# A change to a kernel

A Trainium2 kernel in raw Bass. Each change is traced through the code before it is run; then its result is given, and at the end why.

## The inputs

From the reference program:

~~~python
D_MODEL = 1024
BATCH = 1
SEQ = 256
DEPTH = 2
HEAD_DIM = 64
ROPE_THETA = 10000.0
EPS = 1e-6
F32 = jnp.float32
A_HEADS = 4
MOBA_BLOCK = 256
MOBA_TOPK = 3
MOBA_QCHUNK = 32
B_HEADS = 4
IDX_HEADS = 8
IDX_DIM = 64
DSA_TOPK_MAX = 256
DSA_QCHUNK = 64
C_HEADS = 4
C_VDIM = 2 * HEAD_DIM
DIFF_QCHUNK = 128
N_GROUPS = 4
EXPERTS_PER_GROUP = 8
N_EXPERTS = N_GROUPS * EXPERTS_PER_GROUP
EXPERT_TOPK = 2
D_EXPERT = 512
MOE_BLOCK = 256
A_W = A_HEADS * HEAD_DIM
B_W = B_HEADS * HEAD_DIM
C_QK_W = C_HEADS * HEAD_DIM
C_W = C_HEADS * C_VDIM
IN_SIZES = (A_W, A_W, A_W, B_W, B_W, B_W, IDX_HEADS * IDX_DIM, IDX_DIM, IDX_HEADS,
            C_QK_W, C_QK_W, C_QK_W, C_QK_W, C_W, D_MODEL, D_MODEL, D_MODEL)
D_IN = 3 * A_W + 3 * B_W + IDX_HEADS * IDX_DIM + IDX_DIM + IDX_HEADS + 4 * C_QK_W + C_W + 3 * D_MODEL
kernel_name = 'hybrid_moba_dsa_diffattn_hiermoe'
_drawn_inputs = setup_inputs
def setup_inputs(seed: int = 0) -> dict:
    key = jax.random.key(seed)
    ks = jax.random.split(key, 20)
    def nrm(k, shape, scale):
        return jax.random.normal(k, shape, F32) * scale
    return {
        'x': nrm(ks[0], (BATCH, SEQ, D_MODEL), 1.0),
        'norm_attn': 1.0 + nrm(ks[1], (DEPTH, D_MODEL), 0.02),
        'w_in': nrm(ks[2], (DEPTH, D_MODEL, D_IN), D_MODEL ** -0.5),
        'qk_gain': 1.0 + nrm(ks[3], (DEPTH, 6, HEAD_DIM), 0.02),
        'idx_k_gain': 1.0 + nrm(ks[4], (DEPTH, IDX_DIM), 0.02),
        'diff_lambda': nrm(ks[5], (DEPTH, 4, HEAD_DIM), 0.1),
        'diff_subln_gain': 1.0 + nrm(ks[6], (DEPTH, C_VDIM), 0.02),
        'w_proj_a': nrm(ks[7], (DEPTH, A_W, D_MODEL), A_W ** -0.5),
        'w_proj_b': nrm(ks[8], (DEPTH, B_W, D_MODEL), B_W ** -0.5),
        'w_proj_c': nrm(ks[9], (DEPTH, C_W, D_MODEL), C_W ** -0.5),
        'w_out': nrm(ks[10], (DEPTH, D_MODEL, D_MODEL), D_MODEL ** -0.5),
        'norm_ffn': 1.0 + nrm(ks[11], (DEPTH, D_MODEL), 0.02),
        'w_group': nrm(ks[12], (DEPTH, D_MODEL, N_GROUPS), D_MODEL ** -0.5),
        'b_group': nrm(ks[13], (DEPTH, N_GROUPS), 0.01),
        'w_router': nrm(ks[14], (DEPTH, D_MODEL, N_EXPERTS), D_MODEL ** -0.5),
        'b_router': nrm(ks[15], (DEPTH, N_EXPERTS), 0.01),
        'w_e_gate': nrm(ks[16], (DEPTH, N_EXPERTS, D_MODEL, D_EXPERT), D_MODEL ** -0.5),
        'w_e_up': nrm(ks[17], (DEPTH, N_EXPERTS, D_MODEL, D_EXPERT), D_MODEL ** -0.5),
        'w_e_down': nrm(ks[18], (DEPTH, N_EXPERTS, D_EXPERT, D_MODEL), D_EXPERT ** -0.5),
    }
def setup_inputs(seed=0):
    import zlib
    import numpy as np
    out = dict(_drawn_inputs(seed))
    spreads = {}
    factors = {'b_group': 8.101, 'b_router': 2.94}
    for name, (base, spread) in spreads.items():
        noise = np.random.default_rng([zlib.crc32(name.encode()), seed]).standard_normal(out[name].shape)
        drawn = base * np.exp(spread * noise) if base else spread * noise
        out[name] = jnp.asarray(drawn.astype(out[name].dtype))
    for name, factor in factors.items():
        out[name] = (out[name] * factor).astype(out[name].dtype)
    return out
~~~

## The kernel

This version passes the check below. Parts that the changes do not touch are left out, as marked.

~~~python
from contextlib import ExitStack
import concourse.bass as bass
from concourse import mybir
P = 128
T = 256
NT = T // P
D = 1024
KD = D // P
DEPTH = 2
HD = 64
EPS = 1e-6
SCALE = HD ** -0.5
NHEAD = 4
IDX_HEADS = 8
TOPK = min(256, T // 4)
CV = 2 * HD
# ... lines 17 to 19 left out
FE = 512
KF = FE // P
# ... lines 22 to 28 stand in the diff
QKV = GATES // W
MIX_RING = 4
MIX_SLABS = FULL + 1 + 4
QUARTERS = 4 * MIX_SLABS
QW = KD * W // 4
QBUFS = 4
LEAD = QBUFS - 1
# ... lines 36 to 41 stand in the diff
QA, VA, QB, VB, QI, KI, WI, Q1, K1, VC = 0, 512, 768, 1280, 1536, 2048, 2112, 2120, 2632, 3144
GROUPS = [
# ... lines 44 to 47 left out
    (Q1, 1, 8, 4, 17, 5),
# ... lines 49 to 55 stand in the diff
T_CHUNKS = 13
T_GROUP = [(0, 4), (4, 4), (8, 4), (12, 1), (0, 4), (4, 4)]
MAPS = [("idx", t, T_QI + 2 * g, None) for t in range(NT) for g in range(2)]
# ... lines 59 to 63 left out
UNIT_OF = {}
# ... lines 65 to 67 left out
UNITS = len(UNIT_OF)
V_OF = {"A": VA, "B": VB, "C2": VC}
O_OF = {"A": 0, "B": 256, "C2": 512}
def _order():
    steps = []
    def piece(*chunks):
        steps.extend(("quarter", 4 * s + 2 * half + i) for s, half in chunks for i in range(2))
    def step(*names):
        steps.extend(names)
# ... lines 77 to 80 left out
    piece((3, 0), (3, 1))
    step(("turn", 1))
    piece((4, 0), (4, 1))
# ... lines 84 to 101 stand in the diff
    step(("turn", 5), ("scores", 8))
    piece((10, 0))
    step(("scores", 9))
# ... lines 105 to 115 left out
def trunk(nc, x, norm_attn, w_in, qk_gain, idx_k_gain, diff_lambda, diff_subln_gain, w_proj_a,
          w_proj_b, w_proj_c, w_out, norm_ffn, w_group, b_group, w_router, b_router,
          w_e_gate, w_e_up, w_e_down, c_square, c_rope, c_causal, c_row, c_lam, out):
    F = mybir.dt.float32
    FR = mybir.dt.float32r
# ... lines 121 to 124 left out
    AX = mybir.AxisListType
    ctx = ExitStack()
    with ctx:
        def sb(name, shape, dt=F):
            return ctx.enter_context(nc.sbuf_tensor(name, shape, dt))
        def sem(name):
            return ctx.enter_context(nc.semaphore(name))
        ring = [sb(f"ring{k}", [P, KD * W]) for k in range(MIX_RING)]
        w_hi = nc.alloc_sbuf_tensor_at("w_hi", [P, QBUFS, QW], FR, offset=nc.sbuf_base)
# ... lines 134 to 155 stand in the diff
        causal = sb("causal", [P, NT, T])
        row = sb("row", [P, 72])
        iota64, limits = row[:, 0:64], row[:, 64:67]
        lamc = sb("lamc", [P, DEPTH, 2])
# ... lines 160 to 165 left out
        subln = sb("subln", [P, CV])
        eps = sb("eps", [P, 1])
# ... lines 168 to 170 left out
        hss = sb("hss", [P, NT, NSUM])
        hrt = sb("hrt", [P, NT, NSUM])
        hrs = sb("hrs", [P, NT, NSUM])
        wis = sb("wis", [P, NT, IDX_HEADS])
        m8 = sb("m8", [P, 8])
        mx = sb("mx", [P, 2, NHEAD])
# ... lines 177 to 185 stand in the diff
        lg = sb("lg", [P, NT, NR])
# ... lines 187 to 227 left out
        bank = [ctx.enter_context(nc.psum_tensor(f"bank{b}", [P, 512], F)) for b in range(8)]
# ... lines 229 to 231 left out
        slab_loaded = [sem(f"slab_loaded{k}") for k in range(RING)]
        slab_credit = sem("slab_credit")
# ... lines 234 to 242 left out
        lo_done = sem("lo_done")
        quarter_mm = sem("quarter_mm")
        in_mm = sem("in_mm")
        in_evac = sem("in_evac")
        sums_ready = sem("sums_ready")
        roots_ready = sem("roots_ready")
        rotated = sem("rotated")
        qkT_mm = sem("qkT_mm")
        qkT_act = sem("qkT_act")
        map_mm = sem("map_mm")
        relu_done = sem("relu_done")
# ... lines 254 to 259 left out
        probT_dve = sem("probT_dve")
# ... lines 261 to 266 stand in the diff
        oT_mm = sem("oT_mm")
        oT_hi = sem("oT_hi")
        oT_lo = sem("oT_lo")
        branch_used = sem("branch_used")
        mT_mm = sem("mT_mm")
        mT_hi = sem("mT_hi")
        mT_lo = sem("mT_lo")
# ... lines 274 to 283 left out
        pick_ready = sem("pick_ready")
# ... lines 285 to 308 left out
        def count_of(eng, passes):
            return eng.snap(passes, min_val=0, max_val=4 * DEPTH)
# ... lines 311 to 322 stand in the diff
        @block.sync
        def _(sp):
# ... lines 325 to 331 left out
            with sp.Fori(0, DEPTH) as L:
# ... lines 333 to 347 left out
                w_in_v = w_in[L, :, :].rearrange("(p c) n -> p c n", c=KD)
# ... lines 349 to 355 stand in the diff
                    if n < FULL:
                        sp.dma_start(slab, w_in_v[:, :, W * n:W * n + W]).then_inc(slab_loaded[k], 16)
                    elif n == FULL:
                        sp.dma_start(ring[k][:, 0:KD * TAIL].rearrange("q (c n) -> q c n", c=KD),
                                     w_in_v[:, :, FULL * W:D_IN]).then_inc(slab_loaded[k], 16)
                    elif n < FULL + 3:
                        h = n - FULL - 1
                        for w, a, b in ((w_proj_a, 0, 2), (w_proj_b, 2, 4), (w_proj_c, 4, 8)):
                            sp.dma_start(slab[:, a:b, :],
                                         w[L, :, :].rearrange("(c p) n -> p c n", p=P)[:, :, h * W:h * W + W]).then_inc(slab_loaded[k], 16)
                    else:
# ... lines 367 to 393 stand in the diff
            sp.dma_start(out_view, xres[:, :, :]).then_inc(stored, 16)
            sp.wait_ge(stored, 16)
        @block.tensor
        def _(pe):
# ... lines 398 to 400 left out
            with pe.Fori(0, DEPTH) as L:
# ... lines 402 to 416 left out
                def quarter(n):
# ... lines 418 to 420 left out
                    for t in range(NT):
# ... lines 422 to 425 left out
                        for c in range(2):
                            k = 2 * qc + c
                            mm = parts(bank[t][:, 0:w], n, h_hi[:, k, P * t:P * t + P], h_lo[:, k, P * t:P * t + P],
                                       w * c, w, k == 0, k == KD - 1)
                        if t == 0 and qc == 3:
# ... lines 431 to 438 stand in the diff
                            mm.then_inc(oT_mm, 1)
                turned = [0]
# ... lines 441 to 446 stand in the diff
                            src = ki2[:, t, :] if g == 3 else qkv[:, t, col:col + P]
# ... lines 448 to 456 stand in the diff
                        pe.wait_ge(relu_done, NIDX * L + NIDX)
# ... lines 458 to 502 left out
                def branch_quarter(n):
                    h, qc = (n - BRANCH0) // 4, n % 4
                    r = 3 * h + min(qc, 2)
                    pe.wait_ge(lo_done, QUARTERS * L + n + 1)
# ... lines 507 to 512 stand in the diff
                                       W * c, W, c == 0 and qc < 3, c == 1 and qc != 2)
                    mm.then_inc(quarter_mm, 1)
# ... lines 515 to 521 left out
                def out_quarter(n):
# ... lines 523 to 526 left out
                    for t in range(NT):
                        for h in range(2):
                            mm = parts(bank[4 + 2 * t + h][:, :], n, m_hi[:, t, k, :], m_lo[:, t, k, :], W * h, W, k == 0, k == KD - 1)
                        if t == 0 and k == KD - 1:
# ... lines 531 to 537 stand in the diff
                for n in range(BRANCH0 + 6, OUT0):
                    branch_quarter(n)
                out_quarter(OUT0)
# ... lines 541 to 559 left out
                nc.tensor.matmul(bank[5][:, 2 * NE:3 * NE], ones, chosen[:, 0, :], start=True, stop=False)
# ... lines 561 to 570 stand in the diff
                                                      start=t == 0, stop=t == NT - 1)
                            if c % 4 == 3:
# ... lines 573 to 585 stand in the diff
                            mm = nc.tensor.transpose(bank[6][:, P * t:P * t + P], pickw[:, t, :], ident)
                        mm.then_inc(pickwT_mm, 1)
                        pe.wait_ge(hid_ready, pairs + 1)
                        for c in range(KF):
                            mm = nc.tensor.transpose(bank[4 + c // 2][:, P * (c % 2):P * (c % 2) + P], hid[:, c, :], ident)
# ... lines 591 to 597 stand in the diff
                                pe.wait_ge(pickwT_ready, pairs + 1)
                            for c in range(KF):
                                if h == 0 and c == 2:
# ... lines 601 to 607 stand in the diff
                                        mm.then_inc(slab_credit, 1)
                        for h in range(2):
                            pe.wait_ge((y_act, y_dve)[h], pairs + 1)
                            for t in range(NT):
# ... lines 612 to 617 stand in the diff
            act.sem_inc(in_evac, NT)
            act.wait_ge(consts_in, 96)
# ... lines 620 to 626 stand in the diff
                            act.wait_ge(x_mixed, 4 * L + 2 * t + 2)
                        nc.scalar.activation(xs_flat[:, t, :], xres[:, t, :], ACT.Square, accum_out=ssq[:, t:t + 1]).then_inc(squared, 1)
                        act.wait_ge(squared, NT * (NORMS * L + n) + t + 1)
                        nc.scalar.activation(rt[:, t:t + 1], ssq[:, t:t + 1], ACT.Sqrt, bias=eps[:, 0:1], scale=1.0 / D).then_inc(rooted, 1)
                    act.wait_ge(rstd_ready, NORMS * L + n + 1)
# ... lines 632 to 646 stand in the diff
# ... lines 647 to 649 left out
                def chunk_out(s, t):
# ... lines 651 to 655 left out
                    src = bank[t]
                    if (s, t) == (11, 0):
                        wait_apart(act, rotated, NGROUPS * (L + 1))
                    if s < QKV:
                        nc.scalar.activation(qkv[:, t, W * s:W * s + w], src[:, 0:w], ACT.Copy).then_inc(in_evac, 1)
# ... lines 661 to 673 stand in the diff
                def turn(g):
# ... lines 675 to 680 left out
                def scores(m):
# ... lines 682 to 694 left out
                    for h in range(NHEAD):
                        p = sprob[m % 2][h][:, 0:nk]
                        mm = nc.scalar.activation(p, p, ACT.Exp, bias=nb[:, m % 2, h:h + 1],
                                                  scale=SCALE, accum_out=den[:, m % 2, h:h + 1])
                    mm.then_inc(exp_done, 1)
                def values(m):
                    kind, t, _, _ = MAPS[m]
# ... lines 702 to 729 stand in the diff
                act.wait_ge(edif_ready, L + 1)
                nc.scalar.activation(eexp[:, :], edif[:, :], ACT.Exp).then_inc(eexp_ready, 1)
                wait_apart(act, routed, L + 1)
                n_pass = act.value_load(npass[0:1, 0:1], min_val=1, max_val=4)
# ... lines 734 to 740 stand in the diff
                        act.wait_ge(hidT_mm, 2 * pairs + 1)
                        nc.scalar.activation(hidT[:, 0:2, :].rearrange("q c s -> q (c s)"), bank[4][:, 0:2 * P], ACT.Copy).then_inc(hidT_act, 1)
                        act.wait_ge(down_mm, pairs + 1)
# ... lines 744 to 758 left out
        def _(dve):
# ... lines 760 to 767 left out
            dve.sem_inc(x_dve, 1)
# ... lines 769 to 775 stand in the diff
                        dve.wait_ge(rooted, NT * (NORMS * L + n) + t + 1)
                        last = v.reciprocal(rstd[:, t:t + 1], rt[:, t:t + 1])
                    last.then_inc(rstd_ready, 1)
                    dve.drain()
                    v.tensor_scalar(xs[:, 1, :, :].rearrange("q c p -> q p c"), xres[:, 1, :].rearrange("q (p c) -> q p c", c=KD),
                                    rstd[:, 1:2], None, ALU.mult).then_inc(xs_dve, 1)
                    for t in range(NT):
                        for h in range(2):
                            dve.wait_ge(hT_mm, 4 * (NORMS * L + n) + 2 * t + h + 1)
                            src = bank[4 + 2 * t + h][:, :].rearrange("q (c s) -> q c s", c=4)
                            dst = (h_hi, hnT)[n][:, 4 * h:4 * h + 4, P * t:P * t + P]
                            last = v.tensor_tensor(dst, src, gain[:, 4 * h:4 * h + 4].unsqueeze(2).broadcast_to([P, 4, P]), ALU.mult)
                            if n == 0:
                                dve.drain()
                                for c in range(4):
                                    k = 4 * h + c
                                    last = v.scalar_tensor_tensor(out=h_lo[:, k, P * t:P * t + P], in0=src[:, c, :], scalar=gain[:, k:k + 1],
                                                                  in1=h_hi[:, k, P * t:P * t + P].bitcast(F), op0=ALU.mult, op1=ALU.subtract)
                            last.then_inc(hT_ready, 1)
# ... lines 795 to 803 left out
                for n in range(2):
                    v.tensor_tensor_reduce(xs_flat[:, n, 0:HD], dlam[:, 2 * n, :], dlam[:, 2 * n + 1, :], 1.0, 0.0, ALU.mult, ALU.add,
# ... lines 806 to 827 stand in the diff
# ... lines 828 to 843 left out
                    dve.sem_inc(rotated, 1)
                for g in range(4):
# ... lines 846 to 856 stand in the diff
                    nk = P * (t + 1)
                    dve.wait_ge(relu_done, NIDX * L + m + 1)
                    for h in range(NHEAD):
# ... lines 860 to 867 left out
                def select(t):
                    nk = P * (t + 1)
                    v.tensor_tensor(left[t][:, 0:nk], score[t][:, 0:nk], causal[:, t, 0:nk], ALU.add)
                    dve.drain()
                    for _ in range(TOPK // 8):
                        v.max(m8[:, :], left[t][:, 0:nk])
                        dve.drain()
                        v.match_replace(left[t][:, 0:nk], m8[:, :], left[t][:, 0:nk], TAKEN)
                        dve.drain()
                    v.tensor_scalar(picked[t][:, 0:nk], left[t][:, 0:nk], 2 * NEG, NEG, ALU.is_gt, ALU.mult)
                    dve.drain()
                    v.tensor_tensor(picked[t][:, 0:nk], picked[t][:, 0:nk], causal[:, t, 0:nk], ALU.add)
                    dve.drain()
# ... lines 881 to 899 left out
                def finish(m):
# ... lines 901 to 910 left out
                    sq = pairs_of_heads[m % 2].rearrange("q g (h k) -> q g h k", h=2)[:, :, :, 0:CV]
# ... lines 912 to 930 stand in the diff
                    if kind == "C2":
# ... lines 932 to 946 left out
# ... lines 947 to 969 stand in the diff
                            m = merged[:, t, W * h:W * h + W]
                            last = v.tensor_tensor(m, m, branch[:, t, :], ALU.add)
                    last.then_inc(branch_used, 1)
# ... lines 973 to 981 stand in the diff
                    else:
                        dve.wait_ge(quarter_mm, QUARTERS * (L + 1))
# ... lines 984 to 1060 left out
                with dve.Fori(0, n_pass) as ps:
                    one_hot(0)
                    with dve.Fori(0, PAIRS) as i:
                        pairs = dve.snap((p0 + ps) * PAIRS + i)
                        for h in range(2):
# ... lines 1066 to 1072 stand in the diff
                        dve.wait_ge(hidT_mm, 2 * pairs + 2)
# ... lines 1074 to 1080 stand in the diff
                    dve.drain()
                dve.sem_inc(smalls_free, 1)
# ... lines 1083 to 1110 left out
def kernel(**inputs):
# ... lines 1112 to 1121 left out
    for name, a in arrays.items():
        args.append(nc.dram_tensor(name, a.shape, _mybir.dt.from_np(a.dtype), kind="ExternalInput").ap())
    args.append(nc.dram_tensor("out", (1, T, D), _mybir.dt.float32, kind="ExternalOutput").ap())
# ... lines 1125 to 1127 left out
~~~

## The check

Each version is built for the chip and then run in the instruction-level simulator with its race detector on. The run must end, and the outputs must be finite and agree with the reference within bounds. A version can fail by a data race, a semaphore race, a deadlock, NaN or inf, wrong values, a read of memory that it has not written, or a refusal by the build. The simulator fills memory that was never written with NaN and refuses most reads of bytes that still belong to an earlier tile.

## Change 1, to the kernel above

~~~diff
--- before.py
+++ after.py
@@ -22,7 +22,7 @@
 NR = NG + NE
 D_IN = 6728
 GATES = D_IN - 3 * D
-RING = 6
+RING = 8
 W = 512
 FULL = D_IN // W
 TAIL = D_IN - FULL * W
@@ -36,6 +36,10 @@
 BRANCH0 = 4 * (FULL + 1)
 OUT0 = BRANCH0 + 8
 PAIRS = NE // 2
+PAIR_SLABS = 6
+BODY = 4
+BODIES = PAIRS // BODY
+ROUNDS = BODY * PAIR_SLABS // RING
 SLOTS = 64
 NEG = -1e30
 TAKEN = -3e38
@@ -49,7 +53,7 @@
     (K1, 1, 8, 5, 25, 6),
 ]
 NGROUPS = len(GROUPS)
-NORMED = [g for g, group in enumerate(GROUPS) if group[4] is not None]
+ROOTS = [0, 1, 3, 4]
 NSUM = 33
 NSETS = 8
 T_QA, T_KA, T_QB, T_KB, T_QI, T_KI, T_Q1, T_Q2, T_K1, T_K2 = 0, 2, 4, 6, 8, 12, 0, 2, 4, 6
@@ -84,18 +88,18 @@
     step(("turn", 2), ("roots", 3))
     piece((5, 0))
     step(("turn", 3), ("scores", 0), ("scores", 1), ("scores", 2), ("scores", 3))
-    piece((5, 1), (6, 0))
-    step(("scores", 4))
-    piece((6, 1))
+    piece((5, 1))
+    step(("lambda",), ("scores", 4))
+    piece((6, 0))
     step(("values", 4), ("scores", 5))
-    piece((7, 0))
+    piece((6, 1), (7, 0))
     step(("values", 5), ("scores", 6))
     piece((7, 1))
     step(("values", 6), ("scores", 7))
     piece((8, 0))
-    step(("values", 7), ("roots", 4))
+    step(("values", 7))
     piece((8, 1))
-    step(("roots", 5))
+    step(("roots", 4))
     piece((9, 0))
     step(("turn", 4))
     piece((9, 1))
@@ -134,22 +138,26 @@
         ring.append(sb("ring4", [P, KD * W]))
         w_lo = nc.alloc_sbuf_tensor_at("w_lo", [P, QBUFS, QW], FR, offset=nc.sbuf_base)
         ring.append(sb("ring5", [P, KD * W]))
+        ring.append(nc.alloc_sbuf_tensor_at("ring6", [P, KD * W], F, offset=nc.sbuf_base))
+        h_hi = sb("h_hi", [P, KD, T], FR)
+        h_lo = sb("h_lo", [P, KD, T], FR)
+        SPARE = NT * GATES - KD * W
+        ring.append(nc.alloc_sbuf_tensor_at("ring7", [P, KD * W], F, offset=nc.sbuf_base + 4 * SPARE))
         qkv = sb("qkv", [P, NT, GATES])
         gates = sb("gates", [P, NT, 3 * D])
         xres = sb("xres", [P, NT, D])
         m_lo = nc.alloc_sbuf_tensor_at("m_lo", [P, NT, KD, P], FR, offset=nc.sbuf_base)
         xs = sb("xs", [P, NT, KD, P])
         xs_flat = xs[:, :, :, :].rearrange("q t c p -> q t (c p)")
-        h_hi = sb("h_hi", [P, KD, T], FR)
-        h_lo = sb("h_lo", [P, KD, T], FR)
         m_hi = nc.alloc_sbuf_tensor_at("m_hi", [P, NT, KD, P], FR, offset=nc.sbuf_base)
         qkT = sb("qkT", [P, T_CHUNKS, T])
         gcos = gates[:, :, 2048:2560].rearrange("q t (g d) -> q t g d", g=NSETS)
         gsin = gates[:, :, 2560:3072].rearrange("q t (g d) -> q t g d", g=NSETS)
         gain_b = gates[:, 1, 1600:1600 + 7 * HD].rearrange("q (g d) -> q g d", g=7)
-        merged = qkv[:, :, 0:D]
-        branch = qkv[:, :, D:D + W]
-        hnT = qkv[:, 0, 3 * W:3 * W + KD * T].rearrange("q (c t) -> q c t", c=KD)
+        qkv_flat = qkv[:, :, :].rearrange("q t n -> q (t n)")
+        merged = qkv_flat[:, 0:2 * D].rearrange("q (t n) -> q t n", t=NT)
+        branch = qkv_flat[:, 2 * D:2 * D + 2 * W].rearrange("q (t n) -> q t n", t=NT)
+        hnT = qkv_flat[:, 0:KD * T].rearrange("q (c t) -> q c t", c=KD)
         square = sb("square", [P, 3, P])
         ident, tri, ones = square[:, 0, :], square[:, 1, :], square[:, 2, :]
         rope = sb("rope", [P, 2, NT, HD])
@@ -177,9 +185,9 @@
         nb = sb("nb", [P, 2, NHEAD])
         den = sb("den", [P, 2, NHEAD])
         rden = sb("rden", [P, 2, NHEAD])
-        oss = sb("oss", [P, NHEAD])
-        ort = sb("ort", [P, NHEAD])
-        ors = sb("ors", [P, NHEAD])
+        oss = sb("oss", [P, NT, NHEAD])
+        ort = sb("ort", [P, NT, NHEAD])
+        ors = sb("ors", [P, NT, NHEAD])
         ldot = sb("ldot", [P, 2])
         lexp = sb("lexp", [P, 2])
         nlam = sb("nlam", [P, 1])
@@ -261,6 +269,7 @@
         pv_mm = sem("pv_mm")
         o_ready = sem("o_ready")
         oss_ready = sem("oss_ready")
+        heads_ready = sem("heads_ready")
         ort_ready = sem("ort_ready")
         ldot_ready = sem("ldot_ready")
         lexp_ready = sem("lexp_ready")
@@ -311,12 +320,14 @@
         def wait_apart(eng, signal, value):
             eng.wait_ge(signal, value)
             eng.sem_inc(past_wait, 1)
-        MIX_LOADS = (6, 6, 5, 5, 0, 0)
+        MIX_LOADS = (5, 5, 6, 6, 0, 0, 0, 0)
         def slot_of(n):
-            return (n + 2) % MIX_RING
-        def wait_mix_slab(eng, n, L, pairs0):
+            return n % MIX_RING
+        def pair_slab(j, k):
+            return (PAIR_SLABS * j + k) % RING, (PAIR_SLABS * j + k) // RING
+        def wait_mix_slab(eng, n, L, p0):
             eng.wait_ge(slab_loaded[slot_of(n)],
-                        16 * (MIX_LOADS[slot_of(n)] * L + pairs0 + n // MIX_RING + 1 + (2 if n >= FULL + 1 and slot_of(n) < 2 else 0)))
+                        16 * (MIX_LOADS[slot_of(n)] * L + BODIES * ROUNDS * p0 + n // MIX_RING + 1 + (2 if n // 2 == (FULL + 1) // 2 else 0)))
         def score_bank(m):
             return 6 if m in (1, 3) else 2
         block = ctx.enter_context(nc.Block())
@@ -349,7 +360,7 @@
                 for n in range(MIX_SLABS):
                     k = slot_of(n)
                     if n < MIX_RING:
-                        sp.wait_ge(slab_credit, 6 * pairs0 + k + 1)
+                        sp.wait_ge(slab_credit, PAIR_SLABS * pairs0 + k + 1)
                     else:
                         sp.wait_ge(lo_done, QUARTERS * L + 4 * (n - MIX_RING + 1))
                     slab = ring[k][:, :].rearrange("q (c n) -> q c n", c=KD)
@@ -367,27 +378,30 @@
                         h = n - FULL - 3
                         sp.dma_start(ring[k][:, :].rearrange("q (c n) -> q c n", c=4),
                                      w_out[L, D // 2 * h:D // 2 * h + D // 2, :].rearrange("(c p) n -> p c n", p=P)).then_inc(slab_loaded[k], 16)
-                def load_expert(k, i):
+                def load_expert(pair, j, k):
                     w = (w_e_gate, w_e_up, w_e_down)[k // 2]
-                    sp.dma_start(ring[k][:, :], w[L, 2 * i + k % 2, :, :].rearrange("(p c) n -> p (c n)", p=P)).then_inc(slab_loaded[k], 16)
-                def load_pair(pairs, i):
-                    for k in range(RING):
-                        sp.wait_ge(slab_credit, 6 * pairs + k + 1)
-                        load_expert(k, i)
-                for k in range(MIX_RING):
-                    sp.wait_ge(lo_done, QUARTERS * L + 4 * (MIX_SLABS - MIX_RING + k + 1))
-                    load_expert(k, 0)
-                for k in range(MIX_RING, RING):
-                    sp.wait_ge(quarter_mm, QUARTERS * (L + 1))
-                    load_expert(k, 0)
-                with sp.Fori(1, PAIRS) as i:
-                    load_pair(pairs0 + i, i)
+                    slot = pair_slab(j, k)[0]
+                    sp.dma_start(ring[slot][:, :], w[L, 2 * pair + k % 2, :, :].rearrange("(p c) n -> p (c n)", p=P)).then_inc(slab_loaded[slot], 16)
+                def load_body(pairs, b, first=0):
+                    for n in range(first, BODY * PAIR_SLABS):
+                        sp.wait_ge(slab_credit, PAIR_SLABS * (pairs + BODY * b) + n + 1)
+                        load_expert(BODY * b + n // PAIR_SLABS, n // PAIR_SLABS, n % PAIR_SLABS)
+                for slot, signal, value in ((7, oT_mm, 4 * (L + 1)),
+                                            (2, lo_done, QUARTERS * L + OUT0 - 4), (3, lo_done, QUARTERS * L + OUT0),
+                                            (6, quarter_mm, QUARTERS * L + OUT0),
+                                            (0, lo_done, QUARTERS * L + OUT0 + 4), (1, lo_done, QUARTERS * (L + 1)),
+                                            (4, quarter_mm, QUARTERS * (L + 1)), (5, quarter_mm, QUARTERS * (L + 1))):
+                    wait_apart(sp, signal, value)
+                    load_expert(slot // PAIR_SLABS, slot // PAIR_SLABS, slot % PAIR_SLABS)
+                load_body(pairs0, 0, RING)
+                with sp.Fori(1, BODIES) as b:
+                    load_body(pairs0, b)
                 wait_apart(sp, routed, L + 1)
                 n = sp.value_load(npass[0:1, 0:1], min_val=1, max_val=4)
                 with sp.If(n > 1):
                     with sp.Fori(1, n) as more:
-                        with sp.Fori(0, PAIRS) as i:
-                            load_pair(pairs0 + more * PAIRS + i, i)
+                        with sp.Fori(0, BODIES) as b:
+                            load_body(pairs0 + more * PAIRS, b)
                 sp.reg_add(passes, passes, n)
             sp.wait_ge(x_act, DEPTH)
             sp.wait_ge(x_dve, DEPTH + 1)
@@ -431,8 +445,8 @@
                             mm.then_inc(in_mm, 1)
                     mm.then_inc(quarter_mm, 1)
                 def heads():
-                    pe.wait_ge(o_ready, UNITS * (L + 1))
-                    for t in range(NT):
+                    for t in range(NT):
+                        pe.wait_ge(heads_ready, NT * L + t + 1)
                         for h in range(2):
                             for j in range(4):
                                 mm = nc.tensor.transpose(bank[4 + 2 * t + h][:, P * j:P * j + P], xs[:, t, 4 * h + j, :], ident)
@@ -441,6 +455,8 @@
                 def turn(g):
                     pe.wait_ge(rotated, NGROUPS * L + g + 1)
                     k0, nk = T_GROUP[g]
+                    if turned[0]:
+                        pe.wait_ge(qkT_act, (NGROUPS * NT) * L + turned[0])
                     for t in range(NT):
                         for j in range(nk):
                             col = GROUPS[g][0] + P * j
@@ -448,9 +464,9 @@
                             mm = nc.tensor.transpose(bank[4 + t][:, P * j:P * j + P], src, ident)
                         mm.then_inc(qkT_mm, 1)
                     turned[0] += NT
-                    pe.wait_ge(qkT_act, NGROUPS * NT * L + turned[0])
                 def scores(m):
                     kind, t, tq, tk = MAPS[m]
+                    pe.wait_ge(qkT_act, NGROUPS * NT * L + turned[0])
                     if 2 <= m < NIDX:
                         pe.wait_ge(relu_done, NIDX * L + m - 1)
                     elif m == NIDX:
@@ -507,6 +523,8 @@
                     if r >= 2 and qc < 3:
                         pe.wait_ge(branch_used, 6 * L + r - 1)
                     for t in range(NT):
+                        if n == BRANCH0:
+                            pe.wait_ge(oT_lo, 4 * L + 2 * t + 2)
                         for c in range(2):
                             k = 2 * qc + c
                             mm = parts(bank[2 * (r % 2) + t][:, :], n, h_hi[:, k, P * t:P * t + P], h_lo[:, k, P * t:P * t + P],
@@ -531,7 +549,6 @@
                             mm.then_inc(out_mm, 1)
                     mm.then_inc(quarter_mm, 1)
                 pe.wait_ge(in_evac, NT * ((FULL + 1) * (L + 1)) + NT)
-                pe.wait_ge(oT_lo, 4 * (L + 1))
                 for n in range(BRANCH0, BRANCH0 + 6):
                     branch_quarter(n)
                 turn_merged(0)
@@ -561,10 +578,13 @@
                 nc.tensor.matmul(bank[5][:, 2 * NE:3 * NE], ones, chosen[:, 1, :], start=False, stop=True).then_inc(rank_mm, 1)
                 wait_apart(pe, routed, L + 1)
                 n_pass = pe.value_load(npass[0:1, 0:1], min_val=1, max_val=4)
-                with pe.Fori(0, n_pass) as ps:
-                    with pe.Fori(0, PAIRS) as i:
-                        pairs = pe.snap((p0 + ps) * PAIRS + i)
-                        pe.wait_ge(pick_ready, (p0 + ps) * (PAIRS + 1) + i + 1)
+                def pair_steps(ps, b, j, pairs):
+                        def loaded(k):
+                            slot, times = pair_slab(j, k)
+                            pe.wait_ge(slab_loaded[slot], 16 * (MIX_LOADS[slot] * (L + 1) + ROUNDS * (BODIES * (p0 + ps) + b) + times + 1))
+                        def slab(k):
+                            return ring[pair_slab(j, k)[0]]
+                        pe.wait_ge(pick_ready, (p0 + ps) * (PAIRS + 1) + BODY * b + j + 1)
                         for c in range(KD):
                             for t in range(NT):
                                 mm = nc.tensor.matmul(bank[6 + c // 4][:, P * (c % 4):P * (c % 4) + P], xs[:, t, c, :], pick[:, t, :],
@@ -573,13 +593,13 @@
                                 mm.then_inc(gather_mm, 1)
                         for m in range(2):
                             for k in (2 * m, 2 * m + 1):
-                                pe.wait_ge(slab_loaded[k], 16 * (MIX_LOADS[k] * (L + 1) + pairs + 1))
+                                loaded(k)
                             for c in range(KD):
                                 if m == 0 and c % 4 == 0:
                                     pe.wait_ge(xgT_ready, 2 * pairs + c // 4 + 1)
                                 for e in range(2):
                                     mm = nc.tensor.matmul(bank[4 + m][SLOTS * e:SLOTS * e + SLOTS, :], xgT[:, c, SLOTS * e:SLOTS * e + SLOTS],
-                                                          ring[2 * m + e][:, W * c:W * c + W], start=c == 0, stop=c == KD - 1)
+                                                          slab(2 * m + e)[:, W * c:W * c + W], start=c == 0, stop=c == KD - 1)
                                     if c == KD - 1:
                                         mm.then_inc(slab_credit, 1)
                         for t in range(NT):
@@ -591,7 +611,7 @@
                             if c % 2 == 1:
                                 mm.then_inc(hidT_mm, 1)
                         for k in (4, 5):
-                            pe.wait_ge(slab_loaded[k], 16 * (pairs + 1))
+                            loaded(k)
                         pe.wait_ge(hidT_act, pairs + 1)
                         for h in range(2):
                             if h == 1:
@@ -601,7 +621,7 @@
                                     pe.wait_ge(hidT_dve, pairs + 1)
                                 for e in range(2):
                                     mm = nc.tensor.matmul(bank[7 - h][SLOTS * e:SLOTS * e + SLOTS, :], hidT[:, c, SLOTS * e:SLOTS * e + SLOTS],
-                                                          ring[4 + e][:, D * c + W * h:D * c + W * h + W], start=c == 0, stop=c == KF - 1)
+                                                          slab(4 + e)[:, D * c + W * h:D * c + W * h + W], start=c == 0, stop=c == KF - 1)
                                     if c == KF - 1 and h == 0 and e == 1:
                                         mm.then_inc(down_mm, 1)
                                     if c == KF - 1 and h == 1:
@@ -612,6 +632,10 @@
                                 mm = nc.tensor.matmul(bank[2 * t + h][:, :], pickwT[:, t, :], ysb[:, W * h:W * h + W],
                                                       start=False, stop=True, skip_group_check=True)
                         mm.then_inc(combined, 1)
+                with pe.Fori(0, n_pass) as ps:
+                    with pe.Fori(0, BODIES) as b:
+                        for j in range(BODY):
+                            pair_steps(ps, b, j, pe.snap((p0 + ps) * PAIRS + BODY * b + j))
                 pe.reg_add(passes, passes, n_pass)
         @block.scalar
         def _(act):
@@ -620,7 +644,6 @@
             passes = counter(act, "act")
             with act.Fori(0, DEPTH) as L:
                 p0 = count_of(act, passes)
-                pairs0 = p0 * PAIRS
                 def norm(n):
                     for t in range(NT):
                         if n == 1:
@@ -632,15 +655,15 @@
                     nc.scalar.activation(xs[:, 0, :, :].rearrange("q c p -> q p c"), xres[:, 0, :].rearrange("q (p c) -> q p c", c=KD),
                                          ACT.Copy, scale=rstd[:, 0:1]).then_inc(xs_act, 1)
                 def split_hi(n):
-                    wait_mix_slab(act, n // 4, L, pairs0)
+                    wait_mix_slab(act, n // 4, L, p0)
                     if n >= QBUFS:
                         act.wait_ge(quarter_mm, QUARTERS * L + n - QBUFS + 1)
                     w = QW if n // 4 != FULL else 2 * TAIL
                     nc.scalar.activation(w_hi[:, n % QBUFS, 0:w], ring[slot_of(n // 4)][:, w * (n % 4):w * (n % 4) + w], ACT.Copy).then_inc(hi_done, 1)
                 act.wait_ge(x_dve, L + 1)
+                norm(0)
                 for n in range(LEAD):
                     split_hi(n)
-                norm(0)
                 def quarter(n):
                     if n + LEAD < QUARTERS:
                         split_hi(n + LEAD)
@@ -661,13 +684,13 @@
                     elif s == QKV:
                         v = GATES - QKV * W
                         nc.scalar.activation(qkv[:, t, W * s:GATES], src[:, 0:v], ACT.Copy)
-                        nc.scalar.activation(gates[:, t, 0:W - v], src[:, v:W], ACT.Sigmoid).then_inc(in_evac, 1)
+                        nc.scalar.activation(gates[:, t, 0:W - v], src[:, v:W], ACT.Tanh, scale=0.5).then_inc(in_evac, 1)
                     else:
-                        nc.scalar.activation(gates[:, t, W * s - GATES:W * s - GATES + w], src[:, 0:w], ACT.Sigmoid).then_inc(in_evac, 1)
+                        nc.scalar.activation(gates[:, t, W * s - GATES:W * s - GATES + w], src[:, 0:w], ACT.Tanh, scale=0.5).then_inc(in_evac, 1)
                 def roots(g):
                     _, sets, per, _, h0, _ = GROUPS[g]
-                    nh = sets * per
-                    act.wait_ge(sums_ready, len(NORMED) * L + NORMED.index(g) + 1)
+                    nh = sets * per if g < 4 else NSUM - h0
+                    act.wait_ge(sums_ready, len(ROOTS) * L + ROOTS.index(g) + 1)
                     nc.scalar.activation(hrt[:, :, h0:h0 + nh], hss[:, :, h0:h0 + nh], ACT.Sqrt,
                                          bias=eps[:, 0:1], scale=1.0 / HD).then_inc(roots_ready, 1)
                 turned = [0]
@@ -702,28 +725,31 @@
                     u = UNIT_OF[m]
                     act.wait_ge(probT_mm, 9 * L + (3 * u) // 2 + 1)
                     nc.scalar.activation(probT[u][:, 0, :, :].rearrange("q h t -> q (h t)"), bank[4][:, :], ACT.Copy).then_inc(probT_act, 1)
-                    if kind == "C2":
-                        act.wait_ge(oss_ready, 2 * L + t + 1)
-                        nc.scalar.activation(ort[:, :], oss[:, :], ACT.Sqrt, bias=eps[:, 0:1], scale=1.0 / CV).then_inc(ort_ready, 1)
+                    if (kind, t) == ("C2", NT - 1):
+                        act.wait_ge(oss_ready, NT * (L + 1))
+                        nc.scalar.activation(ort[:, :, :], oss[:, :, :], ACT.Sqrt, bias=eps[:, 0:1], scale=1.0 / CV).then_inc(ort_ready, 1)
                 def heads():
                     pass
-                act.wait_ge(ldot_ready, L + 1)
-                nc.scalar.activation(lexp[:, :], ldot[:, :], ACT.Exp).then_inc(lexp_ready, 1)
+                def exp_lambda():
+                    act.wait_ge(ldot_ready, L + 1)
+                    nc.scalar.activation(lexp[:, :], ldot[:, :], ACT.Exp).then_inc(lexp_ready, 1)
                 for what, *which in ORDER:
-                    {"quarter": quarter, "roots": roots, "turn": turn, "scores": scores, "values": values, "heads": heads}[what](*which)
-                def out_hi(signal_in, value, dst, src, signal_out):
+                    {"quarter": quarter, "roots": roots, "turn": turn, "scores": scores, "values": values, "lambda": exp_lambda, "heads": heads}[what](*which)
+                def out_hi(signal_in, value, dst, src, scale, signal_out):
                     act.wait_ge(signal_in, value)
-                    nc.scalar.activation(dst, src[:, :].rearrange("q (j s) -> q j s", j=4), ACT.Copy).then_inc(signal_out, 1)
+                    nc.scalar.activation(dst, src[:, :].rearrange("q (j s) -> q j s", j=4), ACT.Copy, scale=scale).then_inc(signal_out, 1)
                 for t in range(NT):
+                    if t == 1:
+                        split_hi(BRANCH0 + LEAD)
                     for h in range(2):
-                        out_hi(oT_mm, 4 * L + 2 * t + h + 1, h_hi[:, 4 * h:4 * h + 4, P * t:P * t + P], bank[4 + 2 * t + h], oT_hi)
+                        out_hi(oT_mm, 4 * L + 2 * t + h + 1, h_hi[:, 4 * h:4 * h + 4, P * t:P * t + P], bank[4 + 2 * t + h], 1.0, oT_hi)
                 for n in range(BRANCH0, QUARTERS):
-                    if n + LEAD < QUARTERS:
+                    if BRANCH0 < n < QUARTERS - LEAD:
                         split_hi(n + LEAD)
                     if n in (BRANCH0 + 5, OUT0 + 1):
                         h = (n - BRANCH0) // 8
                         for t in range(NT):
-                            out_hi(mT_mm, 4 * L + 2 * h + t + 1, m_hi[:, t, 4 * h:4 * h + 4, :], bank[(6, 0)[h] + t], mT_hi)
+                            out_hi(mT_mm, 4 * L + 2 * h + t + 1, m_hi[:, t, 4 * h:4 * h + 4, :], bank[(6, 0)[h] + t], 0.5, mT_hi)
                 norm(1)
                 act.wait_ge(gsub_ready, L + 1)
                 nc.scalar.activation(gexp[:, :, :], gsub[:, :, :], ACT.Exp).then_inc(gexp_ready, 1)
@@ -734,7 +760,7 @@
                 with act.Fori(0, n_pass) as ps:
                     with act.Fori(0, PAIRS) as i:
                         pairs = act.snap((p0 + ps) * PAIRS + i)
-                        act.wait_ge(slab_credit, 6 * (pairs0 + ps * PAIRS + i) + RING + 2)
+                        act.wait_ge(slab_credit, PAIR_SLABS * pairs + RING + 2)
                         nc.scalar.activation(sg, bank[4][:, :], ACT.Silu).then_inc(silu_done, 1)
                         act.wait_ge(pickwT_mm, pairs + 1)
                         nc.scalar.activation(pickwT.rearrange("q t s -> q (t s)"), bank[6][:, 0:T], ACT.Copy).then_inc(pickwT_ready, 1)
@@ -769,7 +795,6 @@
             passes = counter(dve, "dve")
             with dve.Fori(0, DEPTH) as L:
                 p0 = count_of(dve, passes)
-                pairs0 = p0 * PAIRS
                 dve.wait_ge(smalls_in, 16 * SMALLS * (L + 1))
                 def norm(n, gain):
                     for t in range(NT):
@@ -806,22 +831,32 @@
                                            ldot[:, n:n + 1])
                 dve.drain()
                 dve.sem_inc(ldot_ready, 1)
+                def sum_squares(g):
+                    col, sets, per, _, h0, _ = GROUPS[g]
+                    nh = sets * per
+                    w = HD * nh
+                    for t in range(NT):
+                        v.tensor_tensor(xs_flat[:, t, W:W + w], qkv[:, t, col:col + w], qkv[:, t, col:col + w], ALU.mult)
+                    dve.drain()
+                    for t in range(NT):
+                        v.tensor_reduce(hss[:, t, h0:h0 + nh], xs_flat[:, t, W:W + w].rearrange("q (h d) -> q h d", h=nh), AX.X, ALU.add)
+                    dve.drain()
                 def rotate(g):
                     col, sets, per, set0, h0, last = GROUPS[g]
                     nh = sets * per
                     w = HD * nh
                     wait_apart(dve, in_evac, NT * ((FULL + 1) * L + last + 1) + NT)
                     if h0 is not None:
-                        for t in range(NT):
-                            v.tensor_tensor(xs_flat[:, t, W:W + w], qkv[:, t, col:col + w], qkv[:, t, col:col + w], ALU.mult)
-                        dve.drain()
-                        for t in range(NT):
-                            v.tensor_reduce(hss[:, t, h0:h0 + nh], xs_flat[:, t, W:W + w].rearrange("q (h d) -> q h d", h=nh), AX.X, ALU.add)
-                        dve.drain()
-                        dve.sem_inc(sums_ready, 1)
-                        dve.wait_ge(roots_ready, len(NORMED) * L + NORMED.index(g) + 1)
-                        v.reciprocal(hrs[:, :, h0:h0 + nh], hrt[:, :, h0:h0 + nh])
-                        dve.drain()
+                        if g != 5:
+                            sum_squares(g)
+                            if g == 4:
+                                wait_apart(dve, in_evac, NT * ((FULL + 1) * L + GROUPS[5][5] + 1) + NT)
+                                sum_squares(5)
+                            dve.sem_inc(sums_ready, 1)
+                            nr = nh if g < 4 else NSUM - h0
+                            dve.wait_ge(roots_ready, len(ROOTS) * L + ROOTS.index(g) + 1)
+                            v.reciprocal(hrs[:, :, h0:h0 + nr], hrt[:, :, h0:h0 + nr])
+                            dve.drain()
                         for t in range(NT):
                             q = qkv[:, t, col:col + w].rearrange("q (h d) -> q h d", h=nh)
                             v.tensor_tensor(q, q, hrs[:, t, h0:h0 + nh].unsqueeze(2).broadcast_to([P, nh, HD]), ALU.mult)
@@ -846,11 +881,6 @@
                     rotate(g)
                 for t in range(NT):
                     v.tensor_scalar(wis[:, t, :], qkv[:, t, WI:WI + IDX_HEADS], IDX_HEADS ** -0.5, None, ALU.mult)
-                dve.wait_ge(lexp_ready, L + 1)
-                v.tensor_tensor(nlam[:, :], lexp[:, 1:2], lexp[:, 0:1], ALU.subtract)
-                dve.drain()
-                v.tensor_tensor(nlam[:, :], nlam[:, :], lamc[:, bass.ds(L, 1), 0:1].rearrange("q a b -> q (a b)"), ALU.subtract)
-                v.tensor_tensor(subln[:, :], subln[:, :], lamc[:, bass.ds(L, 1), 1:2].rearrange("q a b -> q (a b)").broadcast_to([P, CV]), ALU.mult)
                 dve.drain()
                 for m in range(NIDX):
                     _, t, _, _ = MAPS[m]
@@ -912,19 +942,21 @@
                     dst4 = dst.rearrange("q (g h) d -> q g h d", g=2)
                     v.tensor_tensor(sq, dst4, dst4, ALU.mult)
                     dve.drain()
-                    v.tensor_reduce(oss[:, :].rearrange("q (g h) -> q g h", g=2), sq, AX.X, ALU.add).then_inc(oss_ready, 1)
-                    dve.wait_ge(ort_ready, 2 * L + t + 1)
-                    v.reciprocal(ors[:, :], ort[:, :])
-                    dve.drain()
-                    v.tensor_tensor(dst, dst, ors[:, :].unsqueeze(2).broadcast_to([P, NHEAD, CV]), ALU.mult)
-                    dve.drain()
+                    v.tensor_reduce(oss[:, t, :].rearrange("q (g h) -> q g h", g=2), sq, AX.X, ALU.add).then_inc(oss_ready, 1)
                     v.tensor_tensor(dst, dst, subln[:, :].unsqueeze(1).broadcast_to([P, NHEAD, CV]), ALU.mult).then_inc(o_ready, 1)
-                for t in range(NT):
-                    select(t)
+                    if t == NT - 1:
+                        dve.wait_ge(ort_ready, L + 1)
+                        v.reciprocal(ors[:, :, :], ort[:, :, :])
+                        dve.drain()
+                        for t2 in range(NT):
+                            dst = xs_flat[:, t2, 512:1024].rearrange("q (h d) -> q h d", h=NHEAD)
+                            v.tensor_tensor(dst, dst, ors[:, t2, :].unsqueeze(2).broadcast_to([P, NHEAD, CV]), ALU.mult).then_inc(heads_ready, 1)
                 mask(NIDX)
                 for m in range(NIDX, len(MAPS)):
                     kind, t, _, _ = MAPS[m]
                     nk = P * (t + 1)
+                    if kind == "A":
+                        select(t)
                     dve.wait_ge(exp_done, SOFT * L + m - NIDX + 1)
                     v.reciprocal(rden[:, m % 2, :], den[:, m % 2, :])
                     dve.drain()
@@ -947,23 +979,30 @@
                     if m + 1 < len(MAPS):
                         dve.drain()
                         if MAPS[m + 1][0] == "C1" and MAPS[m][0] == "B":
+                            dve.wait_ge(lexp_ready, L + 1)
+                            v.tensor_tensor(nlam[:, :], lexp[:, 1:2], lexp[:, 0:1], ALU.subtract)
+                            dve.drain()
+                            v.tensor_tensor(nlam[:, :], nlam[:, :], lamc[:, bass.ds(L, 1), 0:1].rearrange("q a b -> q (a b)"), ALU.subtract)
+                            v.tensor_tensor(subln[:, :], subln[:, :], lamc[:, bass.ds(L, 1), 1:2].rearrange("q a b -> q (a b)").broadcast_to([P, CV]), ALU.mult)
+                            dve.drain()
                             rotate(4)
                             rotate(5)
                         mask(m + 1)
-                def out_lo(signal_in, value, dst, hi, src, signal_out):
+                def out_lo(signal_in, value, dst, hi, src, scale, signal_out):
                     dve.wait_ge(signal_in, value)
-                    v.tensor_tensor(dst, src[:, :].rearrange("q (j s) -> q j s", j=4), hi.bitcast(F), ALU.subtract).then_inc(signal_out, 1)
+                    v.scalar_tensor_tensor(out=dst, in0=src[:, :].rearrange("q (j s) -> q j s", j=4), scalar=scale, in1=hi.bitcast(F),
+                                           op0=ALU.mult, op1=ALU.subtract).then_inc(signal_out, 1)
                 for t in range(NT):
                     for h in range(2):
                         out_lo(oT_hi, 4 * L + 2 * t + h + 1, h_lo[:, 4 * h:4 * h + 4, P * t:P * t + P],
-                               h_hi[:, 4 * h:4 * h + 4, P * t:P * t + P], bank[4 + 2 * t + h], oT_lo)
+                               h_hi[:, 4 * h:4 * h + 4, P * t:P * t + P], bank[4 + 2 * t + h], 1.0, oT_lo)
                 for r in range(6):
                     h, b = r // 3, r % 3
                     dve.wait_ge(quarter_mm, QUARTERS * L + BRANCH0 + 4 * h + (1, 2, 4)[b])
                     for t in range(NT):
                         gate = gates[:, t, D * b + W * h:D * b + W * h + W]
-                        last = v.tensor_tensor(merged[:, t, W * h:W * h + W] if b == 0 else branch[:, t, :],
-                                               bank[2 * (r % 2) + t][:, :], gate, ALU.mult)
+                        last = v.scalar_tensor_tensor(out=merged[:, t, W * h:W * h + W] if b == 0 else branch[:, t, :],
+                                                      in0=gate, scalar=1.0, in1=bank[2 * (r % 2) + t][:, :], op0=ALU.add, op1=ALU.mult)
                     if b > 0:
                         dve.drain()
                         for t in range(NT):
@@ -973,9 +1012,9 @@
                     dve.drain()
                     if r == 3:
                         for t in range(NT):
-                            out_lo(mT_hi, 4 * L + t + 1, m_lo[:, t, 0:4, :], m_hi[:, t, 0:4, :], bank[6 + t], mT_lo)
+                            out_lo(mT_hi, 4 * L + t + 1, m_lo[:, t, 0:4, :], m_hi[:, t, 0:4, :], bank[6 + t], 0.5, mT_lo)
                 for t in range(NT):
-                    out_lo(mT_hi, 4 * L + 2 + t + 1, m_lo[:, t, 4:8, :], m_hi[:, t, 4:8, :], bank[t], mT_lo)
+                    out_lo(mT_hi, 4 * L + 2 + t + 1, m_lo[:, t, 4:8, :], m_hi[:, t, 4:8, :], bank[t], 0.5, mT_lo)
                 for t in range(NT):
                     if t == 0:
                         dve.wait_ge(out_mm, L + 1)
@@ -1066,7 +1105,7 @@
                             dve.wait_ge(gather_mm, 2 * pairs + h + 1)
                             v.tensor_tensor(xgT[:, 4 * h:4 * h + 4, :], bank[6 + h][:, :].rearrange("q (c s) -> q c s", c=4),
                                             g_ffn[:, 4 * h:4 * h + 4].unsqueeze(2).broadcast_to([P, 4, P]), ALU.mult).then_inc(xgT_ready, 1)
-                        dve.wait_ge(slab_credit, 6 * (pairs0 + ps * PAIRS + i) + RING + 4)
+                        dve.wait_ge(slab_credit, PAIR_SLABS * pairs + RING + 4)
                         dve.wait_ge(silu_done, pairs + 1)
                         v.tensor_tensor(hid.rearrange("q c p -> q p c"), sg.rearrange("q (p c) -> q p c", c=KF),
                                         bank[5][:, :].rearrange("q (p c) -> q p c", c=KF), ALU.mult).then_inc(hid_ready, 1)
@@ -1074,7 +1113,7 @@
                         v.tensor_copy(hidT[:, 2:4, :].rearrange("q c s -> q (c s)"), bank[5][:, 0:2 * P]).then_inc(hidT_dve, 1)
                         dve.wait_ge(pickwT_mm, pairs + 1)
                         one_hot(2 * i + 2)
-                        dve.wait_ge(slab_credit, 6 * (pairs0 + ps * PAIRS + i) + RING + 6)
+                        dve.wait_ge(slab_credit, PAIR_SLABS * pairs + RING + 6)
                         v.tensor_copy(ysb[:, W:D], bank[6][:, :]).then_inc(y_dve, 1)
                     dve.drain()
                     v.tensor_scalar(rank[:, :, 0:NE], rank[:, :, 0:NE], float(SLOTS), None, ALU.subtract)
~~~

### Trace

1. Hunks in order.
- Constants: `RING` 6 to 8; `PAIR_SLABS`, `BODY`, `BODIES`, `ROUNDS` new; `NORMED` becomes `ROOTS`.
- ORDER: a `("lambda",)` step, `roots 5` dropped, pieces shifted.
- SBUF: `ring6` over `h_hi`/`h_lo`; `ring7` over the end of `qkv`; `merged`, `branch`, `hnT` become flat views; `oss`/`ort`/`ors` gain a t dimension.
- Semaphore `heads_ready`; `MIX_LOADS`, `slot_of`, `wait_mix_slab`; SP expert loads.
- PE: `heads`, `turn`, `scores`, the `oT_lo` wait, unrolled `pair_steps`.
- ACT: `norm(0)` ahead of the splits, Tanh gates, merged roots, one `ort`, `exp_lambda`, scale on `out_hi`.
- DVE: `sum_squares`, lambda and `select` moved, C2 finish, gate and lo arithmetic, credit waits.

2. Mix slab counts. FULL is 13, MIX_SLABS 18, BRANCH0 56, OUT0 64, QUARTERS 72. With `n % 4`, slots 0 and 1 take 5 slabs each (0,4,8,12,16 and 1,5,9,13,17). Slots 2 and 3 take 4 each, but slabs 14 and 15 are three DMAs each, giving 6. `MIX_LOADS = (5, 5, 6, 6, ...)` agrees. For n=14 the wait is 14//4+1+2 = 6 loads; for n=16 it is 5 without the extra. `n // 2 == 7` selects exactly 14 and 15.

3. Expert counts. A pass has 96 slabs over 8 slots, 12 each; BODIES*ROUNDS is 4*3 = 12. PE for j=1,k=2 gets slab 8: slot 0, times 1, so the wait is MIX+3*(...)+2, the second load of the body. Last: j=3,k=5 is slab 23, slot 7, times 2. These counts close.

4. Credits. Slab n waits for `6*pairs + n + 1`. The line that seeds `slab_credit` is left out; layer 0 itself needs k+1 before any PE consumption, and the old formulas fit a seed of RING. With 8, slab 8 waits for 9, which is slab 0 consumed. The next layer's mix slab k waits for 96*p0+k+1, which is slab 96*p0-8+k consumed, the last user of that slot. ACT's `PAIR_SLABS * pairs + RING + 2` is both gate slabs consumed. Consistent.

5. Does the prefetch overwrite live bytes? Slot 2 waits for `lo_done` 60, so slab 14's quarters 56..59 are split; slot 3 for 64, slot 0 for 68, slot 1 for 72. Slots 4 and 5 hold `w_hi`/`w_lo` and wait for `quarter_mm` 72. Slot 6 is 4096 floats, exactly `h_hi` plus `h_lo` (2048 each), and waits for 64 quarters, after the last branch matmul that reads them. In the next layer DVE writes `h_hi` only after `hT_mm`, and the Trainium skill's tensor engine page says matmuls complete in program order, so slab 94's reads are behind it. Closed.

6. `ring7`: NT*GATES = 7312, SPARE = 3216, so it covers floats 3216..7311 of `qkv`. `merged` ends at 2048, `branch` at 3072, `hnT` at 2048. Its first load waits for `oT_mm` 4(L+1); PE has by then read every V, and DVE's rotations precede `heads_ready`. ACT's in-projection copies into qkv were waited for through `in_evac`. The offset 12864 is a multiple of 32. `hnT` lies over `merged`; PE transposed `merged` before the norm transposes that gate `hnT`. Views on left-out lines cannot be judged.

7. Can ACT's early split touch `w_hi` over ring4 while PE still reads it in the next layer? Slot 4's final slab is 92. `act.wait_ge(x_dve, L + 1)` comes first, and the printed final DVE increment count (DEPTH+1) follows the layer's residual update. `norm(0)` before the splits needs only DVE's `rstd_ready`, so no cycle shows.

8. Roots. Group 4 has h0 17 and group 5 has 25; NSUM-17 = 16 covers both. `rotate(4)` waits for chunk 6 through GROUPS[5][5], sums both with drains between scratch uses, increments once; ROOTS index 3 on both sides. `rotate(5)` uses `hrs` already filled and drained. ACT reaches `roots 4` after `values 7`, which DVE needs before `rotate(4)`; chunk 6 is evacuated earlier. No deadlock.

9. Lambda. ACT runs `exp_lambda` after piece (5,1), DVE waits for it at the B-to-C1 boundary, ahead of any C2 use of `nlam` and `subln`. PE also walks ORDER, and its dispatch is left out; it already has to pass over `roots`. How it treats a new name is not shown.

10. C2 finish. `oss[:, t]` is reduced from `sq`, then `dst` is scaled by `subln`; the earlier read of `dst` is drained. At t=1 ACT has waited for oss_ready NT*(L+1) and writes `ort` once; DVE waits for L+1, reciprocal, drain, which also separates the subln write from the `ors` multiply. The order of the two factors does not matter. `heads_ready` goes 2L+1, 2L+2 and PE waits for each t. A and B columns were written earlier on DVE and drained.

11. Bank reuse after `turn`. The wait for evacuation is now at the next `turn` or at `scores`. Between turn 4 and turn 5 only quarters run, in banks 0 and 1; `values` follows a `scores` that waits. Banks 4 and 5 are therefore evacuated first. The first turn of a layer follows the `hT_ready` evacuation that supplies h.

12. Branch start. ACT's `split_hi(59)` moves between t=0 and t=1 of `out_hi`, needing quarter_mm 56, already behind PE's in-projection. The loop then covers 57..68, splitting 60..71: nothing missed or repeated. `branch_quarter(56)` waits for oT_lo 4L+2 then 4L+4 before each t's operands.

13. Arithmetic. sigmoid(x) = (tanh(x/2)+1)/2. DVE forms (gate+1)*bank, so `merged` is doubled; `out_hi` and `out_lo` both scale mT by 0.5. The oT calls keep 1.0. Each `scalar_tensor_tensor` has one PSUM input, which the Trainium skill's PSUM page allows for VectorE.

14. `select(t)` now runs inside A's turn, after `mask(NIDX)` and before the B masks that need `picked`. The C1/B boundary test and V order point to A preceding B; the MAPS and `left` lines are unprinted. The instructions stay on DVE with drains.

15. Weighing. The riskiest new access is ring7's load over `qkv`, closed by `oT_mm, 4 * (L + 1)` and the flat views below 3216. Remaining doubt concerns left-out lines: PE's dispatch and other aliases. No fault follows from the printed code, so the forecast is a pass.

Verdict before the run: it passes the check (chance of passing: 77 in 100).

### Result

The version passed the check.

## Why change 1 passed

A near version failed with a data race:

~~~text
RaceCondition: Single-core race (core 0)
READ(wis) without proper synchronization with prior op WRITE(wis) which is DVE instruction #97, but this READ is only synchronized with DVE instructions through #96.
Prior Instruction I-4232 : DVE TensorScalarPtr out=[dt.float32@wis_set:[[16, 128], [1, 8]]] in=[dt.float32@qkv_set+2112:[[7312, 128], [1, 8]], 0.3535533905932738] op0=AluOpType.mult reverse0=False op1=AluOpType.bypass reverse1=False apply_transpose=False is_tensor_scalar_addr=False is_scalar_tensor_tensor=False is_tensor_tensor_scan=False negate_second_output=False 
[cut]
~~~

From that version to this one:

~~~diff
--- before.py
+++ after.py
@@ -326,7 +326,7 @@
         def pair_slab(j, k):
             return (PAIR_SLABS * j + k) % RING, (PAIR_SLABS * j + k) // RING
-        def wait_mix_slab(eng, n, L, pairs0):
+        def wait_mix_slab(eng, n, L, p0):
             eng.wait_ge(slab_loaded[slot_of(n)],
-                        16 * (MIX_LOADS[slot_of(n)] * L + pairs0 + n // MIX_RING + 1 + (2 if n // 2 == (FULL + 1) // 2 else 0)))
+                        16 * (MIX_LOADS[slot_of(n)] * L + BODIES * ROUNDS * p0 + n // MIX_RING + 1 + (2 if n // 2 == (FULL + 1) // 2 else 0)))
         def score_bank(m):
             return 6 if m in (1, 3) else 2
@@ -392,5 +392,5 @@
                                             (0, lo_done, QUARTERS * L + OUT0 + 4), (1, lo_done, QUARTERS * (L + 1)),
                                             (4, quarter_mm, QUARTERS * (L + 1)), (5, quarter_mm, QUARTERS * (L + 1))):
-                    sp.wait_ge(signal, value)
+                    wait_apart(sp, signal, value)
                     load_expert(slot // PAIR_SLABS, slot // PAIR_SLABS, slot % PAIR_SLABS)
                 load_body(pairs0, 0, RING)
@@ -645,5 +645,4 @@
             with act.Fori(0, DEPTH) as L:
                 p0 = count_of(act, passes)
-                pairs0 = p0 * PAIRS
                 def norm(n):
                     for t in range(NT):
@@ -657,5 +656,5 @@
                                          ACT.Copy, scale=rstd[:, 0:1]).then_inc(xs_act, 1)
                 def split_hi(n):
-                    wait_mix_slab(act, n // 4, L, pairs0)
+                    wait_mix_slab(act, n // 4, L, p0)
                     if n >= QBUFS:
                         act.wait_ge(quarter_mm, QUARTERS * L + n - QBUFS + 1)
@@ -797,5 +796,4 @@
             with dve.Fori(0, DEPTH) as L:
                 p0 = count_of(dve, passes)
-                pairs0 = p0 * PAIRS
                 dve.wait_ge(smalls_in, 16 * SMALLS * (L + 1))
                 def norm(n, gain):
@@ -884,4 +882,5 @@
                 for t in range(NT):
                     v.tensor_scalar(wis[:, t, :], qkv[:, t, WI:WI + IDX_HEADS], IDX_HEADS ** -0.5, None, ALU.mult)
+                dve.drain()
                 for m in range(NIDX):
                     _, t, _, _ = MAPS[m]
~~~

One place where the change can break is the end of the rotation block. The moved lambda lines stood between the `wis` writes and the index maps, and two drains stood there with them: one between the `nlam` operations and the last `dve.drain()`. This version moves the lambda lines but keeps that last drain directly after `v.tensor_scalar(wis[:, t, :], ...)`.

The near version differs there by lacking the drain; its other differing lines concern the slab counts and the SP waits, not `wis`. Its message names DVE instruction #97, a write of `wis` with `in=[dt.float32@qkv_set+2112`. 2112 is `WI` with no t offset, so this is the t=0 write; t=1 would add 3656. The read is ordered only through #96. The reader is cut from the message; likely it is the score loop under `for m in range(NIDX)`, whose inner lines are left out. The printed `relu_done` wait there does not show that #97 has finished.

The rule comes from the message: a read needs synchronization with the earlier DVE write. If the reader is on DVE too, program order alone does not count. The Trainium skill's VectorE page agrees that a same-engine read after write is not safe by itself, but also reports that one intervening DVE op removed the stale read. The t=1 write is such an op for #97, so harm on a chip is unclear and not run.

The trace in hindsight. The forecast was right. Step 15 decided it, weighing the `ring7` load closed by step 6. No step tested the `wis` writes: step 9 followed the lambda lines to their new place without asking what their removal left between `wis` and its readers, so the near fault was missed.

Step 7 is false in "needs only DVE's `rstd_ready`": `norm` also waits for `squared`, which ACT itself increments. The absence of a cycle still holds.

Steps 4, 7, 9 and 14 rested on left-out lines: the credit seed, the end of the layer, PE's dispatch of `lambda`, and `MAPS` with `left`. The pass settles these doubts for the simulator.

To carry over. When a block is moved away from between a DVE write and its DVE readers, check that a drain or completion wait still separates the two, as `dve.drain()` does here after the `wis` writes.
